# A change to a kernel

A Trainium2 kernel in raw Bass. Each change is traced through the code before it is run; then its result is given, and at the end why.

## The inputs

From the reference program:

~~~python
D_MODEL = 1024
BATCH = 1
SEQ = 128
DEPTH = 1
DEC_BATCH = 1
DEC_SEQ = 512
PAST_LEN = 128
GRID_W = 64
N_HEADS = 8
N_KV_HEADS = 2
GROUP = N_HEADS // N_KV_HEADS
HEAD_DIM = 64
ATTN_WIDTH = N_HEADS * HEAD_DIM
KV_WIDTH = N_KV_HEADS * HEAD_DIM
WINDOW = 128
BLOCK = 128
ROPE_THETA = 10000.0
AXIS_DIM = HEAD_DIM // 2
AXIS_FREQS = AXIS_DIM // 2
CONV_CH = D_MODEL - ATTN_WIDTH
CONV_K = 31
CONV_PAD = CONV_K // 2
IN_WIDTH = ATTN_WIDTH + 2 * KV_WIDTH + 2 * CONV_CH
MIX_WIDTH = ATTN_WIDTH + CONV_CH
N_KEYS = 128
N_EXPERTS = N_KEYS * N_KEYS
PEER_HEADS = 8
PEER_QDIM = 256
PEER_HALF = PEER_QDIM // 2
PEER_TOPK = 16
PEER_TOKEN_BLOCK = 128
EPS = 1e-6
kernel_name = "hybrid_dit_swa_conformer_peer_step"
_drawn_inputs = setup_inputs
def setup_inputs(seed: int = 0) -> dict:
    key = jax.random.key(seed)
    ks = jax.random.split(key, 24)
    f = jnp.float32
    n = lambda k, shape, s: jax.random.normal(k, shape, f) * s
    return {
        "x_prompt": n(ks[0], (BATCH, SEQ, D_MODEL), 1.0),
        "x_sample": n(ks[1], (DEC_BATCH, DEC_SEQ, D_MODEL), 1.0),
        "cache_k": n(ks[2], (DEC_BATCH, DEPTH, PAST_LEN, N_KV_HEADS, HEAD_DIM), 1.0),
        "cache_v": n(ks[3], (DEC_BATCH, DEPTH, PAST_LEN, N_KV_HEADS, HEAD_DIM), 1.0),
        "c": n(ks[4], (DEC_BATCH, D_MODEL), 1.0),
        "c_ctx": n(ks[5], (D_MODEL,), 1.0),
        "norm1": 1.0 + n(ks[6], (DEPTH, D_MODEL), 0.01),
        "norm2": 1.0 + n(ks[7], (DEPTH, D_MODEL), 0.01),
        "w_ada": n(ks[8], (DEPTH, D_MODEL, 6 * D_MODEL), 0.5 * D_MODEL ** -0.5),
        "b_ada": n(ks[9], (DEPTH, 6 * D_MODEL), 0.02),
        "w_in": n(ks[10], (DEPTH, D_MODEL, IN_WIDTH), D_MODEL ** -0.5),
        "w_out": n(ks[11], (DEPTH, MIX_WIDTH, D_MODEL), MIX_WIDTH ** -0.5),
        "q_norm": 1.0 + n(ks[12], (DEPTH, HEAD_DIM), 0.01),
        "k_norm": 1.0 + n(ks[13], (DEPTH, HEAD_DIM), 0.01),
        "attn_sink": n(ks[14], (DEPTH, N_HEADS), 0.5),
        "conv_dw": n(ks[15], (DEPTH, CONV_K, CONV_CH), CONV_K ** -0.5),
        "conv_dw_b": n(ks[16], (DEPTH, CONV_CH), 0.02),
        "conv_ln_g": 1.0 + n(ks[17], (DEPTH, CONV_CH), 0.01),
        "conv_ln_b": n(ks[18], (DEPTH, CONV_CH), 0.02),
        "conv_pw": n(ks[19], (DEPTH, CONV_CH, CONV_CH), CONV_CH ** -0.5),
        "peer_wq": n(ks[20], (DEPTH, D_MODEL, PEER_HEADS * PEER_QDIM), D_MODEL ** -0.5),
        "peer_keys": n(ks[21], (DEPTH, PEER_HEADS, 2, N_KEYS, PEER_HALF), PEER_HALF ** -0.5),
        "peer_u": n(ks[22], (DEPTH, N_EXPERTS, D_MODEL), D_MODEL ** -0.5),
        "peer_v": n(ks[23], (DEPTH, N_EXPERTS, D_MODEL), 1.0),
    }
def setup_inputs(seed=0):
    import zlib
    import numpy as np
    out = dict(_drawn_inputs(seed))
    spreads = {}
    factors = {'cache_k': 3.197,
     'cache_v': 11.356,
     'norm1': 5.718,
     'norm2': 11.131,
     'q_norm': 8.0,
     'k_norm': 5.518,
     'attn_sink': 8.0,
     'conv_dw_b': 4.348,
     'conv_ln_g': 36.58,
     'conv_ln_b': 17.754}
    for name, (base, spread) in spreads.items():
        noise = np.random.default_rng([zlib.crc32(name.encode()), seed]).standard_normal(out[name].shape)
        drawn = base * np.exp(spread * noise) if base else spread * noise
        out[name] = __import__('jax').numpy.asarray(drawn.astype(out[name].dtype))
    for name, factor in factors.items():
        out[name] = (out[name] * factor).astype(out[name].dtype)
    return out
~~~

## The kernel

This version passes the check below. Parts that the changes do not touch are left out, as marked.

~~~python
from contextlib import ExitStack
import concourse.bass as bass
from concourse import mybir
F32 = mybir.dt.float32
F32R = mybir.dt.float32r
BF16 = mybir.dt.bfloat16
U32 = mybir.dt.uint32
ACT = mybir.ActivationFunctionType
ALU = mybir.AluOpType
AX_X = mybir.AxisListType.X
P = 128
D = 1024
# ... lines 13 to 15 left out
TILES = N // P
TP = TILES - 1
ORDER = (4, 3, 2, 1, 0)
N_GATHER = 2
N_DENSE = TILES - N_GATHER
ND = N_DENSE * P
HEADS, KV, HD = 8, 2, 64
# ... lines 23 to 28 left out
PH = 8
SB = 2 * PH
TOP = 16
SLOTS = PH * TOP
KEYS = 128
# ... lines 34 to 81 left out
COLS = 32
M_SH1, M_SC1, M_G1, M_SH2, M_SC2, M_G2 = (8 * i for i in range(6))
GSTEPS = SLOTS // 16
NUMBER_STEPS = 2 + len(ID_RUNS)
HEAD_STEPS = 2 * 5 * TILES + len(RUNS) + 5 * TILES + 2
TOP_STEPS = 2 * 5 * TILES + len(RUNS) + 4 * TILES
N_SUMMED = TILES - N_GATHER
GR = 4
GB = 16
JB = 8
STEPS = KEYS // JB
# ... lines 93 to 98 stand in the diff
        if t == TP:
            spans, m0 = [(0, True, TP, 1)], 2
        elif t == 0:
            spans, m0 = [(0, True, 0, 2), (2, False, 0, 1)], 2
        elif t == T_L // P - 1:
            spans, m0 = [(0, False, 0, 1), (1, True, t - 1, 2)], 0
        else:
            spans, m0 = [(0, True, t - 1, 3), (3, False, 0, 1)], 1
        units.append((t, pair, spans, m0, sum(s[3] for s in spans)))
    return units
UNITS = attention_units()
# ... lines 110 to 112 left out
def build(nc, x_in, wblk, vecs, consts, kctx, vctx, keys, table, ublk, vtab, y_out, o_k, o_v):
    ctx = ExitStack()
    with ctx:
        def sb(name, shape, dt=F32):
            return ctx.enter_context(nc.sbuf_tensor(name, shape, dt))
        def sem(name):
            return ctx.enter_context(nc.semaphore(name))
# ... lines 120 to 128 left out
        gw = sb("gw", [P, TILES, SLOTS])
# ... lines 130 to 140 left out
        eT = sb("eT", [P, ND], U32)
        e1T, e2T, gT = (sb(n, [P, ND]) for n in ("e1T", "e2T", "gT"))
        slab = sb("slab", [P, 38400])
        def view(c0, *shape):
            n = 1
            for k in shape:
                n *= k
            flat = slab[:, c0:c0 + n]
            names = "abcd"[:len(shape)]
            if len(shape) == 1:
                return flat
            return flat.rearrange(f"p ({' '.join(names)}) -> p {' '.join(names)}", **dict(zip(names, shape)))
# ... lines 153 to 177 left out
        best, besti = view(21504, TILES, 2, TOP), view(21664, TILES, 2, TOP).bitcast(U32)
        scr = view(25344, 2, TILES, P)
        best_less = view(19776, TILES)
        hit_early, hit_late = view(13824, TILES, N_EARLY, EARLY), view(14624, TILES, CAND, EARLY)
        place_early, place_late = (view(c0, TILES * EARLY * n // 2).bitcast(BF16).rearrange("p (t n k) -> p t n k", t=TILES, n=n)
                                   for c0, n in ((22784, N_EARLY), (23184, CAND)))
        half_early, half_late = view(22784, TILES, EARLY, N_EARLY // 2), view(23184, TILES, EARLY, CAND // 2)
        cand, cand2, eid = view(17824, TILES, CAND), view(18080, TILES, CAND), view(35456, TILES, CAND)
        last_early, last_late = view(35712, N_GATHER, N_EARLY, EARLY), view(36032, N_GATHER, CAND, EARLY)
        half_last_early, half_last_late = view(37312, N_GATHER, EARLY, N_EARLY // 2), view(37472, N_GATHER, EARLY, CAND // 2)
# ... lines 188 to 195 stand in the diff
        rows = view(11264, GR, 2 * D)
        gin = view(33792, 2, NG, QUAD * TG)
        wgt = view(36864, 4, ND)
        slab_at = nc.lookup_mloc(slab).addr
        def split(name, c0, shape):
            return nc.alloc_sbuf_tensor_at(name, shape, F32R, offset=slab_at + 4 * c0)
        whi, uhi, vhi = split("whi", 0, [P, 2, ND]), split("uhi", 768, [P, 2, DC, P]), split("vhi", 3072, [P, 2, D])
# ... lines 203 to 208 stand in the diff
        def bank(b, n=1):
            return psum[:, b:b + n, :].rearrange("p a n -> p (a n)")
        ld_vec = sem("ld_vec"); ld_x = sem("ld_x"); ld_con = sem("ld_con"); ld_sel = sem("ld_sel"); ld_key = sem("ld_key"); cond_zero = sem("cond_zero"); ones_set = sem("ones_set"); cond_set = sem("cond_set")
        mod_set = sem("mod_set"); row_copied = sem("row_copied"); ada_tp = sem("ada_tp"); blk_done = sem("blk_done")
        squares = sem("squares"); sums = sem("sums"); sums_read = sem("sums_read"); inverse = sem("inverse"); root = sem("root"); piled = sem("piled"); x_squared = sem("x_squared")
        scaled = sem("scaled"); h_ready = sem("h_ready"); lin_act = sem("lin_act"); lin_dve = sem("lin_dve"); spread = sem("spread")
        znorm = sem("znorm"); rd_set = sem("rd_set"); root_summed = sem("root_summed"); root_inverse = sem("root_inverse"); rooted = sem("rooted"); rot_done = sem("rot_done"); rot_read = sem("rot_read"); qk_ready = sem("qk_ready"); sc_done = sem("sc_done")
        sc_read = sem("sc_read"); mx_ready = sem("mx_ready"); ex_done = sem("ex_done"); p_ready = sem("p_ready"); tp_done = sem("tp_done")
        tp_read = sem("tp_read"); pv_done = sem("pv_done"); attn_ready = sem("attn_ready"); conv_step = sem("conv_step")
        centred = sem("centred"); yscaled = sem("yscaled"); y_ready = sem("y_ready"); sk_done = sem("sk_done"); sk_read = sem("sk_read")
        slot_summed = sem("slot_summed"); less_set = sem("less_set"); exped = sem("exped"); picked = sem("picked"); found = sem("found"); looked = sem("looked")
        ranked = sem("ranked"); folded = sem("folded"); number_step = sem("number_step"); valued = sem("valued"); valued_early = sem("valued_early"); folded_early = sem("folded_early"); h2_tp = sem("h2_tp"); xg_ready = sem("xg_ready"); shift_laid = sem("shift_laid"); q_scaled = sem("q_scaled"); q_shift = sem("q_shift"); mix_hi = sem("mix_hi"); mix_lo = sem("mix_lo"); out_hi = sem("out_hi"); out_lo = sem("out_lo")
# ... lines 221 to 227 stand in the diff
        summed = sem("summed"); evacuated = sem("evacuated"); fin_tp = sem("fin_tp"); fin_read = sem("fin_read"); stored = sem("stored")
        kv_stored = sem("kv_stored")
        lead_in = [sem(f"lead_in{i}") for i in range(N_LEAD)]
        ring_in = [sem(f"ring_in{i}") for i in range(RING)]
        u_in, v_in, g_in, g_out = ([sem(f"{n}{i}") for i in range(2)] for n in ("u_in", "v_in", "g_in", "g_out"))
        row_in = [sem(f"row_in{i}") for i in range(GR)]
        block = ctx.enter_context(nc.Block())
        def V(col, n=1):
            return vec[:, col:col + n]
        ident = con[:, C_ID:C_ID + P]
        lin, stat = (bank(0, 2), bank(2, 2)), bank(4, 2)
        def g_group(b):
            per = P // TG
            return ORDER[N_GATHER + b // per] * per + b % per
        def token_of(b):
            return g_group(b * 4 // TG) * TG + b * 4 % TG
        def hot_a_split(b):
            return 1 if b % 4 == 3 else 2
        def final_src(k):
            return accs[k][:, 0, :] if k < N_GATHER else rows[:, k - N_GATHER, 0:D]
        @block.sync
        def _(sp):
            def load(blk, n):
                def one(j, i=None):
                    at = blk + j
                    src = wblk[at] if i is None else wblk[bass.ds(i * RING + at, 1)].rearrange("a p c n -> (a p) c n")
                    sp.wait_ge(blk_done, at - RING + 1 if i is None else i * RING + (at - RING + 1))
                    sp.dma_start(ring[:, at % RING], src).then_inc(ring_in[at % RING], 16)
                whole = n // RING
                with sp.Fori(0, whole) as i:
# ... lines 258 to 261 left out
            sp.dma_start(vec[:], vecs).then_inc(ld_vec, 16)
            sp.dma_start(lead[0], wblk[0]).then_inc(lead_in[0], 16)
            sp.dma_start(x[:], x_in).then_inc(ld_x, 16)
            sp.dma_start(con[:, 0:C_ROT], consts[:, 0:C_ROT]).then_inc(ld_sel, 16)
            for j in range(1, N_LEAD):
                sp.dma_start(lead[j], wblk[j]).then_inc(lead_in[j], 16)
            sp.wait_ge(blk_done, ADA_G)
            for at in range(N_LEAD, N_LEAD + RING):
                sp.dma_start(ring[:, at % RING], wblk[at]).then_inc(ring_in[at % RING], 16)
            for dst, src in ((con[:, C_ROT:], consts[:, C_ROT:]), (kc, kctx), (vc, vctx)):
                sp.dma_start(dst, src).then_inc(ld_con, 16)
            load(N_LEAD + RING, S_OUT - N_LEAD - RING)
            sp.dma_start(keyT, keys).then_inc(ld_key, 16)
            load(S_OUT, S_END - S_OUT)
            vv = vtab.rearrange("(i j two) n -> j i (two n)", i=KEYS, two=2)
            def u_pair(b, r):
                sp.dma_start(uraw[:, b].rearrange("p two c n -> p (two c n)"), ublk[r].rearrange("a p n -> (a p) n")).then_inc(u_in[b], 16)
            def v_pair(b, r):
                sp.dma_start(vraw[:, b].rearrange("p two n -> p (two n)"), vv[r].rearrange("a i n -> (a i) n")).then_inc(v_in[b], 16)
            def weights_quad(b, r):
                sp.dma_start(gin[:, b].rearrange("p g m -> p (g m)"), g_dram[r].rearrange("a i g m -> (a i) (g m)")).then_inc(g_in[b], 16)
# ... lines 283 to 298 stand in the diff
            def group_out(b, q0, q1, done):
                sp.dma_start(g_dram[q0:q1, :, g_group(b), :].rearrange("q i m -> i q m"),
                             gbuf[:, b % 2].rearrange("p k t -> p (k t)").rearrange("p (q m) -> p q m", m=QUAD * TG)[:, q0:q1, :]).then_inc(done, 16)
            quads = KEYS // QUAD
# ... lines 303 to 321 stand in the diff
                load_quad(2 * i + 1, 1)
                load_quad(2 * i + 2, 0)
            load_quad(quads - 1, 1, True)
            for k in range(TILES):
                t = ORDER[k]
                sp.wait_ge(fin_read, DC * (k + 1))
                sp.dma_start(y_out[:, :, t * P:(t + 1) * P], x[:, :, t * P:(t + 1) * P]).then_inc(stored, 16)
            sp.wait_ge(stored, 16 * TILES)
        @block.tensor
        def _(pe):
# ... lines 332 to 338 left out
            def ada(seq, b, j0=0, j1=ADA_G):
                for j in range(j0, j1):
                    w = weights(seq + j - j0)
                    for c in range(DC):
                        at = COLS * (c % 4)
                        last = pe.matmul(psum[at:at + COLS, b, j * P:(j + 1) * P], scond[:, c, :], w[:, c, :], start=(c < 4), stop=(c >= DC - 4))
# ... lines 345 to 359 left out
            def linear(dst, w, src, chunks=DC, p0=T_L, fresh=None):
                for c in range(chunks):
                    if fresh is not None:
                        pe.wait_ge(h_ready, fresh + c + 1)
# ... lines 364 to 471 left out
            def score(un):
# ... lines 473 to 475 left out
                for cc in range(2):
# ... lines 477 to 479 left out
                    for at, own, t0, m in spans:
                        for g in range(KV):
                            part = slice(HD * g, HD * g + HD)
# ... lines 483 to 591 left out
            def query_blocks(i, first):
                for j in range(2 if first else 0, RING):
                    pe.wait_ge(lin_act, N_IN + N_PW + j - 1 if first else i * RING + (N_IN + N_PW + j - 1))
# ... lines 595 to 615 left out
            pe.wait_ge(h2_tok, 2 * N_GATHER)
            for k in range(N_DENSE):
                pe.wait_ge(picked, 1)
                pe.wait_ge(dense_looked, 2 * (k + 1))
                pe.wait_ge(slot_summed, 1 + N_SUMMED * (PH - 1))
                pe.transpose(psum[:, k, 0:P], ef[:, N_GATHER + k, :], ident)
                pe.transpose(psum[:, k, P:2 * P], gw[:, N_GATHER + k, :], ident).then_inc(by_slot, 1)
            pe.wait_ge(mod_set, GROUPS1 + 1 + N_MID)
            early = [(n, c, k) for n in range(2) for c in range(DC) for k in range(3)]
            for b in range(ND // 4):
# ... lines 626 to 628 left out
                if b >= 4:
                    pe.wait_ge(g_laid, b - 3)
                for m in range(4):
                    last = pe.matmul(psum[:, 4 + b % 4, m * P:(m + 1) * P], hot_a[:, b % 4, m, :], hot_b[:, b % 4, m, :], start=True, stop=True)
                last.then_inc(g_made, 1)
                if b == ND // 8:
                    pe.wait_ge(slot_set, N_DENSE)
                    pe.wait_ge(hsplit, 2)
                    pe.wait_ge(ulo_set, 2)
                if b >= ND // 8:
                    n, c, k = early[b - ND // 8]
                    w, m = ((uhi[:, n], hhi), (uhi[:, n], hlo), (ulo[:, n], hhi))[k]
                    last = pe.matmul(psum[:, n, 0:ND], w[:, c, :], m[:, c, :], start=(c == 0 and k == 0), stop=(c == DC - 1 and k == 2))
                    if c == DC - 1 and k == 2:
                        last.then_inc(act_done, 1)
            def activations(n, jj):
                b = jj % 2
                pe.wait_ge(uhi_set, n + 1)
                pe.wait_ge(ulo_set, n + 1)
                pe.wait_ge(gel_set, n - 1)
                m_ = 0
                for c in range(DC):
                    for w, m in ((uhi[:, b], hhi), (uhi[:, b], hlo), (ulo[:, jj % 4], hhi)):
                        last = pe.matmul(psum[:, b, 0:ND], w[:, c, :], m[:, c, :], start=(m_ == 0), stop=(m_ == 3 * DC - 1))
                        m_ += 1
                last.then_inc(act_done, 1)
            def outputs(n, jj, start, stop):
                b, r = jj % 2, jj % 4
                for s_ in (whi_set, wlo_set, vhi_set, vlo_set):
                    pe.wait_ge(s_, n + 1)
                for t in range(N_DENSE):
                    part = slice(t * P, (t + 1) * P)
                    for half in range(2):
                        cols = slice(512 * half, 512 * (half + 1))
# ... lines 663 to 674 stand in the diff
                    outputs(i * JB + (jj - 1), jj - 1, False, False)
            outputs(KEYS - 1, JB - 1, False, True)
            for k in range(TILES):
                if k < N_GATHER:
                    pe.wait_ge(summed, k + 1)
                else:
                    pe.wait_ge(evacuated, k - N_GATHER + 1)
                for half in range(2):
                    if k:
                        pe.wait_ge(fin_read, DC * (k - 1) + 4 * half + 4)
                    for c in range(4):
                        last = pe.transpose(psum[:, half, c * P:(c + 1) * P], final_src(k)[:, (4 * half + c) * P:(4 * half + c + 1) * P], ident)
                    last.then_inc(fin_tp, 1)
        @block.scalar
        def _(act):
            def add_shift(half, col, chunks=range(DC)):
                for c in chunks:
                    act.wait_ge(scaled, DC * half + c + 1)
# ... lines 693 to 702 left out
            def copy_rows(done, dst, b):
                act.wait_ge(blk_done, done)
                act.copy(dst, psum[:, b, :]).then_inc(row_copied, 1)
# ... lines 706 to 714 left out
            for b, (kind, c) in enumerate(IN_KINDS):
                act.wait_ge(blk_done, in_done(b))
                src = lin[b % 2][:, 0:N]
                if kind == "v":
                    act.copy(vtok.rearrange("p t n -> p (t n)"), src).then_inc(lin_act, 1)
# ... lines 720 to 804 left out
            def finish_query(j):
                act.wait_ge(blk_done, S_WQ + j + 1)
                act.copy(qshift[:, j, :], lin[j][:, N:N + 2]).then_inc(q_shift, 1)
# ... lines 808 to 816 left out
            act.copy(hhi[:], h[:, :, 0:ND]).then_inc(hsplit, 1)
            def query(b):
# ... lines 819 to 821 left out
                act.copy(q[:, b % RING, :], lin[b % 2][:, 0:N]).then_inc(lin_act, 1)
# ... lines 823 to 849 left out
            for k in range(N_GATHER):
                for half in range(2):
                    act.wait_ge(h2_tp, 2 * k + half + 1)
                    act.copy(h2tok[:, k, 512 * half:512 * (half + 1)], psum[:, 2 * k + half, :]).then_inc(h2_tok, 1)
# ... lines 854 to 857 left out
            weights_of(PH - 1)
            copy_rows(S_ADA3 + 2 * ADA_G, modrow[2][:, 1], 5)
            def u_lead(n, jj, first=False):
                act.wait_ge(u_in[jj // 2 % 2], n * 4 - 4 * (jj % 4) + 16)
                if not (first and jj < 2):
                    act.wait_ge(act_done, n - 1)
                act.copy(uhi[:, jj % 2], uraw[:, jj // 2 % 2, jj % 2]).then_inc(uhi_set, 1)
            act.wait_ge(hsplit, 2)
            for n in range(2):
                u_lead(n, n, True)
            for k in range(N_DENSE):
                t = ORDER[N_GATHER + k]
                act.wait_ge(by_slot, k + 1)
                act.copy(eT[:, t * P:(t + 1) * P], psum[:, k, 0:P]).then_inc(slot_number, 1)
                act.copy(gT[:, t * P:(t + 1) * P], psum[:, k, P:2 * P])
                act.activation(gnT[:, t * P:(t + 1) * P], psum[:, k, P:2 * P], ACT.Copy, scale=-1.0).then_inc(slot_set, 1)
            def distance(b):
                if b % (P // 4) == 0:
                    act.wait_ge(halves_set, b * 4 // P + 1)
                col = token_of(b) + 3
                act.activation(away[:, b % 4, :], con[:, C_IOTA:C_IOTA + KEYS], ACT.Abs, bias=e2T[:, col:col + 1], scale=-1.0).then_inc(away_set, 1)
            def hot_row(b):
                col = token_of(b) + 3
                act.wait_ge(away_set, b + 1)
                if b >= 4:
# ... lines 883 to 888 stand in the diff
            for b in range(2):
                hot_row(b)
            for b in range(ND // 4):
                if b + 3 < ND // 4:
                    distance(b + 3)
                if b + 2 < ND // 4:
                    hot_row(b + 2)
                group, m = divmod(b, TG // 4)
# ... lines 897 to 913 stand in the diff
            def coefficients(n, jj, static=False):
                for e in range(2):
                    at = 2 * (jj % JB) + e
                    act.wait_ge(dots, 2 * n + (e + 1))
                    act.activation(ge[:, at:at + 1], av[:, at:at + 1], ACT.Gelu).then_inc(gelued, 1)
# ... lines 919 to 930 stand in the diff
                coefficients(jj, jj, True)
            with act.Fori(1, STEPS - 1) as i:
                for jj in range(JB):
                    v_lead(i * JB + jj, jj)
                    u_lead(i * JB + (jj + 1), jj + 1)
                    gelu(i * JB + jj, jj)
                    w_lead(i * JB + jj, jj)
                    coefficients(i * JB + jj, jj)
            for jj in range(JB):
                n = KEYS - JB + jj
                v_lead(n, jj)
                if jj + 1 < JB:
                    u_lead(n + 1, jj + 1)
                gelu(n, jj)
                w_lead(n, jj)
                coefficients(n, jj, True)
            for t in range(N_DENSE):
                k = N_GATHER + t
                act.wait_ge(out_done, KEYS)
                act.wait_ge(summed, N_GATHER)
                act.copy(final_src(k), bank(2 + 2 * ORDER[k], 2)).then_inc(evacuated, 1)
        @block.vector
        def _(v):
            steps = [0]
            def step(ins):
                steps[0] += 1
                return ins.then_inc(dve_step, 1)
            def settle():
                v.wait_ge(dve_step, steps[0])
            def read_mod(k, b, n, col):
                v.wait_ge(ada_tp, GROUPS1 - 1 + k)
                bias = V(V_BADA + col, n).unsqueeze(2).broadcast_to([P, n, 2])
                v.tensor_tensor(mod[:, col:col + n, :], psum[:, b, 0:2 * n].rearrange("p (c k) -> p c k", k=2), bias, ALU.add).then_inc(mod_set, 1)
# ... lines 964 to 969 left out
            def inverse_mean(k, r, src, width):
                v.wait_ge(sums, k)
                v.tensor_scalar(r, src, 1.0 / width, EPS, ALU.mult, ALU.add).then_inc(sums_read, 1)
                v.wait_ge(sums_read, k)
                v.reciprocal(r, r).then_inc(inverse, 1)
            def read_pair(g):
# ... lines 976 to 978 left out
                v.tensor_tensor(mod[:, 0:2 * DC, :].rearrange("p (s c) k -> p s c k", s=2)[:, :, pair, :],
                                psum[:, TURN_BANK[g], 2 * ADA_G * g:2 * ADA_G * (g + 1)].rearrange("p (s c k) -> p s c k", s=2, c=2), bias, ALU.add).then_inc(mod_set, 1)
# ... lines 981 to 984 left out
            def rms_scale(half, root_k, chunks=range(DC)):
                v.wait_ge(root, root_k)
                for c in chunks:
                    v.scalar_tensor_tensor(out=h[:, c, 0:T_L], in0=x[:, c, 0:T_L], scalar=gain[:, half, 0, c:c + 1], in1=rb[:, 0:T_L],
                                           op0=ALU.mult, op1=ALU.mult)
                    v.scalar_tensor_tensor(out=h[:, c, T_L:N], in0=x[:, c, T_L:N], scalar=gain[:, half, 1, c:c + 1], in1=rb[:, T_L:N],
                                           op0=ALU.mult, op1=ALU.mult).then_inc(scaled, 1)
            def taps(c, k0, k1):
                for k in range(k0, k1):
# ... lines 994 to 1000 left out
                    else:
                        v.wait_ge(conv_step, TAP_OPS * c + k - 1)
                        ins = v.scalar_tensor_tensor(out=dst, in0=src, scalar=w, in1=dst, op0=ALU.mult, op1=ALU.add)
# ... lines 1004 to 1255 left out
            def tried_numbers(k):
                t = N_GATHER + k
                for hit, place, n in ((hit_early, place_early, N_EARLY), (hit_late, place_late, CAND)):
                    v.tensor_tensor(hit[:, t], place[:, t], eid[:, t, 0:n].unsqueeze(2).broadcast_to([P, n, EARLY]), ALU.mult).then_inc(tried, 1)
            def dense_numbers(k):
                t = N_GATHER + k
                for part, hit in enumerate((hit_early, hit_late)):
                    at = (PH - 1) * TOP + EARLY * part
                    v.wait_ge(tried, 2 * k + part + 1)
                    v.tensor_reduce(ef[:, t, at:at + EARLY], hit[:, t].rearrange("p n k -> p k n"), AX_X, ALU.add).then_inc(dense_looked, 1)
            def u_rest(n, jj):
                v.wait_ge(uhi_set, n + 1)
                v.tensor_tensor(ulo[:, jj % 4], uraw[:, jj // 2 % 2, jj % 2], uhi[:, jj % 2].bitcast(F32), ALU.subtract).then_inc(ulo_set, 1)
            exh = ex.rearrange("p t h k -> p (t h) k")
            v.wait_ge(found, 2 * PH)
            v.wait_ge(number_step, PH * NUMBER_STEPS)
            v.wait_ge(looked, 2 * (PH - 1))
            v.wait_ge(slot_summed, 1 + N_SUMMED * (PH - 1))
            tried_numbers(0)
            v.wait_ge(exped, PH)
            step(v.reciprocal(den[:], den[:]))
            dense_numbers(0)
            tried_numbers(1)
            settle()
            v.tensor_tensor(gw[:].rearrange("p t (h k) -> p (t h) k", h=PH), exh, den[:].unsqueeze(2).broadcast_to([P, TILES * PH, TOP]), ALU.mult)\
                .then_inc(picked, 1)
            dense_numbers(1)
            tried_numbers(2)
            read_mod(2 + N_MID, 6, N_ADA3, M_G2)
            dense_numbers(2)
            for k in range(N_DENSE):
# ... lines 1287 to 1297 stand in the diff
                for b in range(k * P // 4, (k + 1) * P // 4):
                    if b >= 4:
                        v.wait_ge(g_made, b - 3)
                    for m in range(3):
                        col = token_of(b) + m
                        v.tensor_scalar(hot_b[:, b % 4, m, :], con[:, C_IOTA:C_IOTA + KEYS], e2T[:, col:col + 1], gT[:, col:col + 1],
                                        ALU.is_equal, ALU.mult)
                    m0 = hot_a_split(b)
                    col, wide = token_of(b) + m0, [P, 4 - m0, KEYS]
                    v.tensor_tensor(hot_a[:, b % 4, m0:4, :], con[:, C_IOTA:C_IOTA + KEYS].unsqueeze(1).broadcast_to(wide),
                                    e1T[:, col:col + 4 - m0].unsqueeze(2).broadcast_to(wide), ALU.is_equal).then_inc(hot_b_set, 1)
                if k == 0:
                    v.wait_ge(folded_early, PH)
                    v.wait_ge(folded, N_GATHER * PH)
                    for part, half in enumerate((half_last_early, half_last_late)):
                        at = (PH - 1) * TOP + EARLY * part
                        v.tensor_reduce(ef[:, 0:N_GATHER, at:at + EARLY], half, AX_X, ALU.add).then_inc(looked, 1)
                    v.wait_ge(looked, 2 * PH)
                    step(v.tensor_copy(idxu[:, 0:N_GATHER], ef[:, 0:N_GATHER]))
# ... lines 1317 to 1319 left out
            v.wait_ge(h2_tok, 2 * N_GATHER)
            def w_rest(n, jj):
                v.wait_ge(whi_set, n + 1)
                v.wait_ge(w_set, n + 1)
                v.tensor_tensor(wlo[:, jj % 4, :], wgt[:, jj % 4, :], whi[:, jj % 2, :].bitcast(F32), ALU.subtract).then_inc(wlo_set, 1)
            def v_rest(n, jj):
                v.wait_ge(vhi_set, n + 1)
                v.tensor_tensor(vlo[:, jj % 4, :], vraw[:, jj // 2 % 2, jj % 2, :], vhi[:, jj % 2, :].bitcast(F32), ALU.subtract).then_inc(vlo_set, 1)
            def weigh(n, jj):
                v.wait_ge(gel_set, n + 1)
                v.wait_ge(g_in[jj // QUAD], 2 * n - 2 * jj + 16)
                m = jj % QUAD
                wb = wgt[:, jj % 4, :].rearrange("p (g t) -> p g t", t=TG)
                v.tensor_tensor(wb, wb, gin[:, jj // QUAD, :, m * TG:(m + 1) * TG], ALU.mult).then_inc(w_set, 1)
            def dot(n, jj, k, e):
                sl = 2 * jj + e
# ... lines 1336 to 1365 stand in the diff
                    expert_step(GSTEPS, 1, fresh=True)
                with v.Fori(k * GSTEPS + 1, (k + 1) * GSTEPS - k) as i:
                    expert_step(i, k)
            expert_step(STEPS - 1, N_GATHER - 1, False, True)
            v.wait_ge(row_used, N_GATHER * SLOTS)
            for k in range(N_GATHER):
                v.tensor_tensor(accs[k][:, 0, :], accs[k][:, 0, :], accs[k][:, 1, :], ALU.add).then_inc(summed, 1)
            for k in range(TILES):
                t = ORDER[k]
                for c in range(DC):
# ... lines 1376 to 1378 left out
                    v.scalar_tensor_tensor(out=xc, in0=psum[:, c // 4, (c % 4) * P:(c % 4 + 1) * P], scalar=mod[:, M_G2 + c, int(t == TP):int(t == TP) + 1],
                                           in1=xc, op0=ALU.mult, op1=ALU.add).then_inc(fin_read, 1)
        @block.gpsimd
        def _(pool):
            pool.memset(scond[:], 0.0).then_inc(cond_zero, 1)
            pool.memset(ones[:], 1.0).then_inc(ones_set, 1)
            def look_up(i, order, hit_early, hit_late, half_early, half_late):
# ... lines 1386 to 1390 left out
                pool.tensor_scalar(bestf[:, :, 0, :], bestf[:, :, 0, :], float(KEYS), None, ALU.mult).then_inc(number_step, 1)
# ... lines 1392 to 1404 left out
                part = slice(0, len(order))
                each = [P, len(order), N_EARLY, EARLY]
                pool.tensor_tensor(hit_early[:, part], place_early[:, part], eid[:, part, 0:N_EARLY].unsqueeze(3).broadcast_to(each), ALU.mult).then_inc(valued_early, 1)
                for k, t in enumerate(order):
                    pool.tensor_tensor(hit_late[:, t], place_late[:, t], eid[:, t, :].unsqueeze(2).broadcast_to([P, CAND, EARLY]), ALU.mult).then_inc(valued, 1)
                    if t < N_GATHER:
                        pool.wait_ge(valued, i * TILES + (k + 1))
                        pool.tensor_tensor(half_late[:, t].rearrange("p k n -> p n k"), hit_late[:, t, 0:CAND // 2], hit_late[:, t, CAND // 2:CAND], ALU.add).then_inc(folded, 1)
                pool.wait_ge(valued_early, i + 1)
                pool.tensor_tensor(half_early[:, 0:N_GATHER].rearrange("p t k n -> p t n k"), hit_early[:, 0:N_GATHER, 0:N_EARLY // 2],
                                   hit_early[:, 0:N_GATHER, N_EARLY // 2:], ALU.add).then_inc(folded_early, 1)
            pool.wait_ge(hsplit, 1)
            pool.tensor_tensor(hlo[:], h[:, :, 0:ND], hhi[:].bitcast(F32), ALU.subtract).then_inc(hsplit, 1)
# ... lines 1418 to 1421 left out
            def fetch_pair(n, jj, copies, static=False, wait=True):
                q_ = jj % JB
                half = q_ // 4
                if q_ % 4 == 0:
                    pool.tensor_copy(ixr[:, half, :], idxf[:, 2 * n:2 * n + 8] if static else idxf[:, bass.ds(2 * n, 8)]).then_inc(ix_copied, 1)
                    pool.wait_ge(ix_copied, copies)
                for e in range(2):
                    sl = 2 * q_ + e
                    if wait:
                        pool.wait_ge(row_used, 2 * n + (e + 1 - GR))
                    pool.sem_inc(paced_pool, 1)
                    pool.indirect_dma_start(out=rows[:, sl % GR, :], out_offset=None, in_=table,
                                            in_offset=bass.IndirectOffsetOnAxis(ap=ixr[:, half, sl % 8:sl % 8 + 1], axis=0)).then_inc(row_in[sl % GR], 16)
            pool.wait_ge(row_copied, (N_ADA1 + N_ADA2 + N_ADA3) // ADA_G)
            pool.wait_ge(ada_tp, GROUPS1 + 1 + N_MID)
            pool.wait_ge(hsplit, 2)
            pool.wait_ge(h2_tok, 2 * N_GATHER)
# ... lines 1439 to 1557 left out
~~~

## The check

Each version is built for the chip and then run in the instruction-level simulator with its race detector on. The run must end, and the outputs must be finite and agree with the reference within bounds. A version can fail by a data race, a semaphore race, a deadlock, NaN or inf, wrong values, a read of memory that it has not written, or a refusal by the build. The simulator fills memory that was never written with NaN and refuses most reads of bytes that still belong to an earlier tile. The race detector takes semaphore waits and drains, with what follows from them, as order. Queue order serves between TensorE's matmuls and transposes, except in the row-tile case below; on another engine it does not order a compute instruction's write after an earlier compute instruction's read, whatever the distance. It also counts as data races, when nothing orders them, two engines on one PSUM bank and 32-partition quadrant, reads included; two matmuls from different row tiles of one tiling mode into one bank and quadrant; and two Pool instructions in which different Q7 cores both read or both write the same 16 partitions, the cores being counted from each operand's start partition. A wait on an engine's compute instruction covers its earlier compute instructions. Most reads of SBUF or PSUM bytes last written under another tensor's name are refused, padding included.

## Change 1, to the kernel above

~~~diff
--- before.py
+++ after.py
@@ -93,6 +93,7 @@
 TG = 32
 NG = ND // TG
 QUAD = 4
+GELU_AT = 84
 def attention_units():
     units = []
     for t, pair in ((TP, 0), (0, 0), (TP, 1), (0, 1), *((t, pair) for t in range(1, T_L // P) for pair in range(QC // 2))):
@@ -188,8 +189,9 @@
         ex = view(18608, TILES, PH, TOP)
         count = view(19248, CAND * EARLY // 2).bitcast(BF16).rearrange("p (n k) -> p n k", n=CAND)
         accs = (view(9216, 2, D), view(23552, 2, D))
-        e1u, e2u = (view(33792 + n, ND).bitcast(U32) for n in (0, ND))
-        gnT, away = view(34560, ND), view(34944, 4, KEYS)
+        e1u, e2u = (view(n, P).bitcast(U32) for n in (0, P))
+        gnT, away = view(38016, ND), view(256, 4, KEYS)
+        v_raw0 = view(35584, D)
         hot_a, hot_b = view(9216, 4, 4, P), view(3072, 4, 4, P)
         gbuf = view(19456, 2, KEYS, TG)
         uraw, vraw = view(5120, 2, 2, DC, P), view(19456, 2, 2, D)
@@ -203,6 +205,7 @@
         ulo, vlo, wlo = split("ulo", 5120, [P, 4, DC, P]), split("vlo", 19456, [P, 4, D]), split("wlo", 36864, [P, 4, ND])
         mhi, mlo = split("mhi", 19824, [P, DC, N]), split("mlo", 11904, [P, DC, N])
         ohi, olo = split("ohi", 24944, [P, 2, DC, P]), split("olo", 36352, [P, 2, DC, P])
+        vlo0 = split("vlo0", 35584, [P, D])
         hhi, hlo = split("hhi", 27648, [P, DC, ND]), split("hlo", 30720, [P, DC, ND])
         g_dram = nc.dram_tensor("g_dram", [KEYS // QUAD, P, NG, QUAD * TG], F32).ap()
         psum = ctx.enter_context(nc.psum_tensor("psum", [P, 8, 512], F32))
@@ -221,7 +224,7 @@
         h2_tok = sem("h2_tok"); dve_step = sem("dve_step"); topk_step = sem("topk_step"); paced = sem("paced")
         paced_pool = sem("paced_pool"); by_slot = sem("by_slot"); slot_number = sem("slot_number"); slot_set = sem("slot_set"); tried = sem("tried"); dense_looked = sem("dense_looked"); halves_set = sem("halves_set")
         hot_a_set = sem("hot_a_set"); hot_b_set = sem("hot_b_set"); hot_c_set = sem("hot_c_set"); away_set = sem("away_set")
-        g_made = sem("g_made"); g_first = sem("g_first"); g_laid = sem("g_laid"); hsplit = sem("hsplit"); uhi_set = sem("uhi_set"); ulo_set = sem("ulo_set")
+        g_made = sem("g_made"); v_first = sem("v_first"); w_first = sem("w_first"); whi_first = sem("whi_first"); wlo_first = sem("wlo_first"); quad_in = [sem("quad_in0"), sem("quad_in1")]; g_laid = sem("g_laid"); hsplit = sem("hsplit"); uhi_set = sem("uhi_set"); ulo_set = sem("ulo_set")
         vhi_set = sem("vhi_set"); vlo_set = sem("vlo_set"); act_done = sem("act_done"); gel_set = sem("gel_set"); w_set = sem("w_set")
         whi_set = sem("whi_set"); wlo_set = sem("wlo_set"); out_done = sem("out_done"); row_used = sem("row_used")
         ix_copied = sem("ix_copied"); dots = sem("dots"); gelued = sem("gelued"); coef = sem("coef");
@@ -283,16 +286,15 @@
             def block(r):
                 return slice(r, r + 1) if isinstance(r, int) else bass.ds(r, 1)
             def load_quad(q_, odd, last=False, first=False):
-                sp.wait_ge(act_done, 4 * q_ - 2)
-                u_pair(0, block(2 * q_))
+                if not first:
+                    sp.wait_ge(act_done, 4 * q_ - 2)
+                    u_pair(0, block(2 * q_))
                 sp.wait_ge(out_done, 4 * q_ - 2)
                 v_pair(0, block(2 * q_))
                 sp.wait_ge(act_done, 4 * q_)
                 u_pair(1, block(2 * q_ + 1))
                 if not last:
                     sp.wait_ge(w_set, 4 * q_)
-                    if first:
-                        sp.wait_ge(g_out[1], 16 * (NG // 2))
                     weights_quad(1 - odd, block(q_ + 1))
                 sp.wait_ge(out_done, 4 * q_)
                 v_pair(1, block(2 * q_ + 1))
@@ -303,19 +305,24 @@
             sp.wait_ge(blk_done, S_END)
             for b in range(2):
                 u_pair(b, slice(b, b + 1))
+            sp.wait_ge(folded_early, PH)
+            sp.wait_ge(folded, N_GATHER * PH)
+            sp.dma_start(v_raw0, vv[0:1].rearrange("a i n -> (a i) n")[:, 0:D]).then_inc(v_first, 16)
             for b in range(NG - 1):
                 sp.wait_ge(g_laid, 8 * (b + 1))
                 group_out(b, 0, quads, g_out[b % 2])
+                sp.dma_start(gin[:, 0, g_group(b), :], gbuf[:, b % 2, 0:QUAD, :].rearrange("p k t -> p (k t)")).then_inc(quad_in[b % 2], 16)
+            sp.wait_ge(g_out[0], 16 * (NG // 2))
+            sp.wait_ge(quad_in[0], 16 * (NG // 2))
+            sp.dma_start(vraw[:, 0, 1, :], vv[0:1].rearrange("a i n -> (a i) n")[:, D:2 * D]).then_inc(v_in[0], 16)
             sp.wait_ge(g_laid, ND // 4)
-            group_out(NG - 1, 0, 2, g_first)
-            sp.wait_ge(g_out[0], 16 * (NG // 2))
-            v_pair(0, slice(0, 1))
-            sp.wait_ge(g_out[1], 16 * (NG // 2 - 1))
-            sp.wait_ge(g_first, 16)
-            weights_quad(0, slice(0, 1))
+            group_out(NG - 1, 0, quads, g_out[1])
             v_pair(1, slice(1, 2))
+            sp.wait_ge(act_done, 2)
+            u_pair(0, slice(2, 3))
+            sp.wait_ge(out_done, 1)
+            sp.wait_ge(g_out[1], 16 * (NG // 2))
             weights_quad(1, slice(1, 2))
-            group_out(NG - 1, 2, quads, g_out[1])
             load_quad(1, 1, first=True)
             load_quad(2, 0)
             with sp.Fori(1, (quads - 2) // 2) as i:
@@ -663,12 +670,29 @@
                         for k, (w, m) in enumerate(((whi[:, b], vhi[:, b]), (whi[:, b], vlo[:, r]), (wlo[:, r], vhi[:, b]))):
                             last = pe.matmul(psum[:, 2 + 2 * t + half, :], w[:, part], m[:, cols], start=start and k == 0, stop=stop and k == 2)
                 last.then_inc(out_done, 1)
+            def first_outputs(t):
+                part = slice(t * P, (t + 1) * P)
+                for half in range(2):
+                    cols = slice(512 * half, 512 * (half + 1))
+                    for k, (w, m) in enumerate(((whi[:, 0], vhi[:, 0]), (whi[:, 0], vlo0), (wlo[:, 0], vhi[:, 0]))):
+                        last = pe.matmul(psum[:, 2 + 2 * t + half, :], w[:, part], m[:, cols], start=k == 0, stop=False)
+                return last
+            pe.wait_ge(vhi_set, 1)
+            pe.wait_ge(vlo_set, 1)
+            pe.wait_ge(whi_first, 1)
+            pe.wait_ge(wlo_first, 1)
+            pe.wait_ge(g_laid, ND // 4 - 2)
+            first_outputs(1)
             pe.wait_ge(g_laid, ND // 4)
+            first_outputs(2)
+            pe.wait_ge(whi_set, 1)
+            pe.wait_ge(wlo_set, 1)
+            first_outputs(0).then_inc(out_done, 1)
             for jj in range(JB):
                 if jj >= 2:
                     activations(jj, jj)
-                if jj:
-                    outputs(jj - 1, jj - 1, jj == 1, False)
+                if jj >= 2:
+                    outputs(jj - 1, jj - 1, False, False)
             with pe.Fori(1, STEPS) as i:
                 for jj in range(JB):
                     activations(i * JB + jj, jj)
@@ -883,6 +907,15 @@
                     act.wait_ge(g_made, b - 3)
                 act.activation(hot_b[:, b % 4, 3, :], away[:, b % 4, :], ACT.Relu, bias=gT[:, col:col + 1], scale=gnT[:, col:col + 1])\
                     .then_inc(hot_c_set, 1)
+            gwf = gw[:].rearrange("p t s -> p (t s)")
+            def v_lead(n, jj, first=False):
+                act.wait_ge(v_in[jj // 2 % 2], n * 4 - 4 * (jj % 4) + 16)
+                if not (first and jj < 2):
+                    act.wait_ge(out_done, n - 1)
+                act.copy(vhi[:, jj % 2, :], vraw[:, jj // 2 % 2, jj % 2, :]).then_inc(vhi_set, 1)
+            def gelu(n, jj):
+                act.wait_ge(act_done, n + 1)
+                act.activation(wgt[:, jj % 4, :], psum[:, jj % 2, 0:ND], ACT.Gelu).then_inc(gel_set, 1)
             act.wait_ge(slot_set, N_DENSE)
             for b in range(3):
                 distance(b)
@@ -897,17 +930,22 @@
                 act.wait_ge(g_made, b + 1)
                 if m == 0 and group >= 2:
                     act.wait_ge(g_out[group % 2], 16 * (group // 2))
+                    act.wait_ge(quad_in[group % 2], 16 * (group // 2))
                 act.copy(gbuf[:, group % 2, :, 4 * m:4 * m + 4],
                          psum[:, 4 + b % 4, :].rearrange("p (t k) -> p k t", t=4)).then_inc(g_laid, 1)
-            gwf = gw[:].rearrange("p t s -> p (t s)")
-            def v_lead(n, jj, first=False):
-                act.wait_ge(v_in[jj // 2 % 2], n * 4 - 4 * (jj % 4) + 16)
-                if not (first and jj < 2):
-                    act.wait_ge(out_done, n - 1)
-                act.copy(vhi[:, jj % 2, :], vraw[:, jj // 2 % 2, jj % 2, :]).then_inc(vhi_set, 1)
-            def gelu(n, jj):
-                act.wait_ge(act_done, n + 1)
-                act.activation(wgt[:, jj % 4, :], psum[:, jj % 2, 0:ND], ACT.Gelu).then_inc(gel_set, 1)
+                if b == GELU_AT:
+                    gelu(0, 0)
+                elif b == ND // 4 - 3:
+                    act.wait_ge(v_first, 16)
+                    act.copy(vhi[:, 0, :], v_raw0).then_inc(vhi_set, 1)
+                elif b == ND // 4 - 2:
+                    act.wait_ge(w_first, 1)
+                    act.copy(whi[:, 0, P:ND], wgt[:, 0, P:ND]).then_inc(whi_first, 1)
+            act.wait_ge(g_laid, ND // 4)
+            act.copy(gin[:, 0, g_group(NG - 1), :].rearrange("p (k t) -> p k t", t=TG), gbuf[:, (NG - 1) % 2, 0:QUAD, :]).then_inc(g_in[0], 16)
+            gelu(1, 1)
+            act.wait_ge(w_set, 1)
+            act.copy(whi[:, 0, 0:P], wgt[:, 0, 0:P]).then_inc(whi_set, 1)
             def w_lead(n, jj):
                 act.wait_ge(w_set, n + 1)
                 act.copy(whi[:, jj % 2, :], wgt[:, jj % 4, :]).then_inc(whi_set, 1)
@@ -919,12 +957,10 @@
                     act.wait_ge(gelued, 2 * n + (e + 1))
                     g_col = slice(2 * n + e, 2 * n + e + 1) if static else bass.ds(2 * n + e, 1)
                     act.activation(cf[:, at:at + 1], gwf[:, g_col], ACT.Copy, scale=ge[:, at:at + 1]).then_inc(coef, 1)
-            for jj in range(JB):
-                if jj < 2:
-                    gelu(jj, jj)
+            coefficients(0, 0, True)
+            for jj in range(1, JB):
                 v_lead(jj, jj, True)
-                if jj:
-                    u_lead(jj + 1, jj + 1)
+                u_lead(jj + 1, jj + 1)
                 if jj >= 2:
                     gelu(jj, jj)
                 w_lead(jj, jj)
@@ -1287,11 +1323,11 @@
                 t = ORDER[N_GATHER + k]
                 part = slice(t * P, (t + 1) * P)
                 v.wait_ge(slot_number, k + 1)
-                step(v.tensor_scalar(e1u[:, part], eT[:, part], 7, None, ALU.logical_shift_right))
-                step(v.tensor_scalar(e2u[:, part], eT[:, part], KEYS - 1, None, ALU.bitwise_and))
+                step(v.tensor_scalar(e1u[:], eT[:, part], 7, None, ALU.logical_shift_right))
+                step(v.tensor_scalar(e2u[:], eT[:, part], KEYS - 1, None, ALU.bitwise_and))
                 settle()
-                step(v.tensor_copy(e1T[:, part], e1u[:, part]))
-                step(v.tensor_copy(e2T[:, part], e2u[:, part]))
+                step(v.tensor_copy(e1T[:, part], e1u[:]))
+                step(v.tensor_copy(e2T[:, part], e2u[:]))
                 settle()
                 v.sem_inc(halves_set, 1)
                 v.wait_ge(slot_set, k + 1)
@@ -1336,30 +1372,52 @@
                 v.wait_ge(row_in[sl % GR], 8 * n - 8 * (jj % (GR // 2)) + 16)
                 v.scalar_tensor_tensor(out=rows[:, sl % GR, 0:D], in0=rows[:, sl % GR, 0:D], scalar=1.0, in1=h2tok[:, k, :],
                                        op0=ALU.mult, op1=ALU.mult, accum_out=av[:, sl:sl + 1]).then_inc(dots, 1)
-            def add_row(n, jj, k, e, first=False, fresh=False):
+            def add_row(n, jj, k, e, fresh=False):
                 sl = 2 * jj + e
                 v.wait_ge(coef, 2 * n + (e + 1))
                 if fresh:
                     v.tensor_scalar(accs[k][:, e, :], rows[:, sl % GR, D:2 * D], cf[:, sl:sl + 1], None, ALU.mult).then_inc(row_used, 1)
                     return
-                if not first:
-                    v.wait_ge(row_used, 2 * n + e)
+                v.wait_ge(row_used, 2 * n + e)
                 v.scalar_tensor_tensor(out=accs[k][:, e, :], in0=rows[:, sl % GR, D:2 * D], scalar=cf[:, sl:sl + 1], in1=accs[k][:, e, :],
                                        op0=ALU.mult, op1=ALU.add).then_inc(row_used, 1)
+            def first_block():
+                wb = wgt[:, 0, :].rearrange("p (g t) -> p g t", t=TG)
+                per = P // TG
+                v.wait_ge(gel_set, 1)
+                v.wait_ge(quad_in[0], 16 * (NG // 2))
+                v.wait_ge(quad_in[1], 16 * (NG // 2 - 1))
+                v.tensor_tensor(wb[:, per:], wb[:, per:], gin[:, 0, per:, 0:TG], ALU.mult).then_inc(w_first, 1)
+                dot(0, 0, 0, 0)
+                v.wait_ge(vhi_set, 1)
+                v.tensor_tensor(vlo0[:], v_raw0, vhi[:, 0, :].bitcast(F32), ALU.subtract).then_inc(vlo_set, 1)
+                v.wait_ge(whi_first, 1)
+                v.wait_ge(w_first, 1)
+                v.tensor_tensor(wlo[:, 0, P:ND], wgt[:, 0, P:ND], whi[:, 0, P:ND].bitcast(F32), ALU.subtract).then_inc(wlo_first, 1)
+                v.wait_ge(g_in[0], 16)
+                v.tensor_tensor(wb[:, 0:per], wb[:, 0:per], gin[:, 0, 0:per, 0:TG], ALU.mult).then_inc(w_set, 1)
+                dot(0, 0, 0, 1)
+                v.wait_ge(whi_set, 1)
+                v.wait_ge(w_set, 1)
+                v.tensor_tensor(wlo[:, 0, 0:P], wgt[:, 0, 0:P], whi[:, 0, 0:P].bitcast(F32), ALU.subtract).then_inc(wlo_set, 1)
+                v.wait_ge(g_made, ND // 4)
+                for e in range(2):
+                    add_row(0, 0, 0, e, fresh=True)
             def expert_step(i, k, first=False, last=False, fresh=False):
-                for jj in range(JB):
+                if first:
+                    first_block()
+                for jj in range(int(first), JB):
                     n = i * JB + jj
                     v_rest(n, jj)
-                    if not (last and jj == JB - 1 or first and jj == 0):
+                    if not (last and jj == JB - 1):
                         u_rest(n + 1, (jj + 1) % JB)
                     weigh(n, jj)
                     dot(n, jj, k, 0)
                     w_rest(n, jj)
                     dot(n, jj, k, 1)
                     for e in range(2):
-                        add_row(n, jj, k, e, first and jj == 0 and e == 0, fresh and jj == 0)
-            v.wait_ge(g_made, ND // 4)
-            expert_step(0, 0, True, fresh=True)
+                        add_row(n, jj, k, e, fresh=fresh and jj == 0)
+            expert_step(0, 0, True)
             for k in range(N_GATHER):
                 if k == 1:
                     v.wait_ge(g_out[1], 16 * (NG // 2))
~~~

### Trace

1. Hunks in order.
- `GELU_AT = 84` is added.
- `e1u`/`e2u` shrink to slab columns 0..128 and 128..256. `gnT` moves to 38016..38400 and `away` to 256..768. `v_raw0` is new at 35584..36608.
- `vlo0` is a split tensor over the same bytes as `v_raw0`.
- `g_first` goes. `v_first`, `w_first`, `whi_first`, `wlo_first` and `quad_in[2]` come.
- SP: `load_quad(first)` drops its first u load. An early DMA fills `v_raw0`. Each group's first quad goes gbuf to `gin[:, 0]`, and `vraw[:, 0, 1]` is loaded alone. The last group goes out whole.
- PE: `first_outputs` runs on tiles 1, 2, 0 (banks 4-5, 6-7, 2-3).
- ACT: gelu, vhi and whi of block 0 move into the batch loop. A gbuf to gin copy is added for the last group.
- DVE: e1u/e2u indexing changes, `first_block` is added, and `add_row`/`expert_step` are simplified.

2. Constants: ND = 384, ND // 4 = 96 batches, NG = 12, TILES = 5. `g_group` gives b 0..3 → 8..11, b 4..7 → 4..7, b 8..11 → 0..3. `place_early` spans 22784..23184, so TILES * EARLY * N_EARLY // 2 fits 400. `hit_early` spans 13824..14624, so N_EARLY * EARLY fits 160. With TOP = 16 in an early and a late part, EARLY = 8 and N_EARLY = 20. CAND is the 16-candidate count, 50, so `cand` takes 250 of its 256 columns.

3. Banks of the first outputs. Batch b uses bank 4 + b % 4, so 92..95 use 4, 5, 6, 7. `first_outputs(1)` writes 4 and 5 after `pe.wait_ge(g_laid, ND // 4 - 2)`, which is 94: ACT has read batches 92 and 93. `first_outputs(2)` writes 6 and 7 after g_laid 96. `first_outputs(0)` writes 2 and 3, whose older by_slot data was read before slot_set reached 3. Each bank gets one start per half at k == 0, and the Trainium skill's zero region is one bank per written quadrant, so no open group is cleared. This closes.

4. Is act_done 1 reachable at b = 84? `early` has 48 entries from b = 48. The 24th is at b = 71 and the 48th at b = 95. gelu(0,0) reads bank 0 after act_done 1, while the matmuls then running write bank 1. wgt slot 0 is 36864..37248, below half_last_early at 37312. No clash with that tenant.

5. vhi slot 0 is 3072..4096, hot_b slots 0 and 1. Their last batches are 92 and 93, and the copy at b = 93 follows `g_made` >= 94. whi[:, 0, P:ND] is 128..384: e2u, plus away slot 0. away slot 0 was last read by hot_row(92), and g_made 95 covers it through hot_c_set as PE consumes it. e2u was last read before the third halves_set, awaited at b = 64. These close. Older tenants of 0..768 and 38016..38400 would be partly in lines left out.

6. Is gin[:, 0] complete at its reads? `quad_in[0]` >= 96 covers SP groups 0, 2, ..., 10. `quad_in[1]` >= 80 covers 1, 3, 5, 7, 9. gin groups 4..11 are SP groups 0..7, so they are present. The last SP group, 11 → gin group 3, is copied by ACT with g_in[0] += 16, and DVE waits `g_in[0], 16` before `wb[:, 0:per]`. Later, weigh(4) with jj // 4 = 1 needs g_in[1] >= 16. Block 1 needs g_in[0] >= 2 - 2 + 16. Counts hold.

7. gbuf reuse: group 10 is the last user of gbuf 0 (19456..23552). `vraw[:, 0, 1]` (20480..21504) and v_pair(1) (21504..23552) follow g_out[0] 96 and quad_in[0] 96. v_lead(1,1) needs v_in[0] >= 16, which one DMA gives. For gbuf 1, ACT waits on both g_out and quad_in. This closes.

8. Is there a cycle? ACT at b = 94 waits w_first. DVE needs gel_set 1 (b = 84), quad_in from g_laid 88 and 80, and g_made up to 92 in its batch loop. None needs ACT past b = 93. The dot at slots 0 and 1 needs Pool rows, which wait on nothing of this block. `coefficients(0, 0)` follows dots 2 and DVE then waits coef. SP at `out_done` 1 waits on PE, which needs whi_set and wlo_set; neither needs g_in[1]. No deadlock is found.

9. Who used 35584..36608 before the early DMA `sp.dma_start(v_raw0, ...)`? `last_early` is 35712..36032, `last_late` is 36032..36832, and `eid = view(35456, TILES, CAND)` is 35456..35706. Pool writes and reads the first two. SP waits `folded_early, PH` and `folded, N_GATHER * PH`, so Pool's multiplies and folds are finished: a wait on the later Pool instruction covers the earlier ones. Pool's eid reads are covered too.

10. eid has a second reader. DVE's `tried_numbers(k)` reads `eid[:, t, 0:n]` for t = N_GATHER + k = 2, 3, 4. Those are columns 35556..35606, 35606..35656 and 35656..35706. The DMA writes from 35584, so it covers the end of tile 2 and all of tiles 3 and 4. Does any SP wait follow these reads? SP's preceding waits are `blk_done` S_END and the two fold counts. None is on `tried`, `dense_looked`, `picked` or `by_slot`. `group_out`'s g_laid waits would imply them through by_slot and slot_set, but the new DMA precedes the first of those in SP's queue.

11. Can the fold counts imply the DVE reads indirectly? DVE starts tried_numbers after `number_step, PH * NUMBER_STEPS`, that is, after Pool has finished eid of the last head. Pool then goes on to its own last multiplies and folds. The printed tail of look_up waits only on `valued` and `valued_early`, Pool's own semaphores. DVE's tiles 3 and 4 stand behind `exped, PH`, the reciprocal and dense_numbers, so nothing printed holds Pool back for them. Lines 1392 to 1404 are left out. The only printed consumer of `tried` is DVE's dense_numbers.

12. Can `blk_done` S_END imply them? It comes from PE's last weight blocks. DVE's read_mod for M_G2 comes after tried_numbers(2) and waits ada_tp, which is downstream of those blocks. The dependence runs from blocks to DVE, not back. PE waits on `picked` and dense_looked only in the by_slot loop, after its block work. So the DMA write and the DVE reads of 35584..35706 have no order.

13. Was this place protected before? gin slot 1 (35328..36864) was first written by `weights_quad(1, slice(1, 2))`, after g_laid 96, hence after by_slot and dense_looked. The hazard comes from moving a write of those bytes ahead of g_laid.

14. Remaining places. `u_pair(0, slice(2, 3))` waits act_done 2, so ulo slots 0 and 1 are spent. `weights_quad(1, ...)` overwrites vlo0 only after out_done 1. accs[0] over hot_a is written after g_made 96. e1u/e2u are reused per k after settle. All close.

15. Weighing: the first fault met is the early `v_raw0` DMA against DVE's eid reads in tried_numbers, a write after a read between SP's DMA and VectorE with only Pool's folds awaited. A detector working on order reports it whatever the timing. If timing let the DMA win, the expert numbers would also be corrupt, but the race comes first. The residual doubt is an unseen wait in Pool's omitted lines. The forecast is a data race.

Verdict before the run: it fails with a data race (chance of passing: 22 in 100).

### Result

The version failed with a data race.

~~~text
RaceCondition: Single-core race (core 0)
WRITE(slab) without proper synchronization with prior op READ(slab) which is DVE instruction #1115, but this WRITE is only synchronized with DVE instructions through #1113. The current op is SDMA packets on HWDGE queue of SP (qSPDynamicHW) engines 0,1,2,3,4,5,6,7,8,9,10,11,12,13,14,15 (#99 on engine 0).
Prior Instruction I-7243 : DVE TensorTensor out=[dt.float32@slab_set+15424:[[38400, 128], [1, 400]]] in=[dt.bfloat16@slab_set+47168:[[76800, 128], [1, 400]], dt.float32@slab_set+35556:[[38400, 128], [1, 50], [0, 8]]] op=AluOpType.mult  update:S[tried]++1
Current Instruction I-194 :  SP DMACopy wait:S[folded]>=16 out=[dt.float32@slab_set+35584:[[38400, 128], [1, 1024]]] in=[dt.float32@vtab_set:[[131072, 128], [1, 1024]]] queue=qSPDynamicHW mode=Copy oob_is_err=True cce_op=AluOpType.bypass single_packet=False ant_dge_precooked=True  update:S[v_first]+=16
~~~

## Trying a fix

Step 10 of the trace found this fault. The message's WRITE is the `v_raw0` DMA into columns 35584..36608; its READ, DVE #1115, is `tried_numbers(0)` reading `eid` at 35556 into `hit_late` tile 2 (15424). SP's fold waits cover DVE only through #1113.

~~~diff
--- before.py
+++ after.py
@@ -308,4 +308,5 @@
             sp.wait_ge(folded_early, PH)
             sp.wait_ge(folded, N_GATHER * PH)
+            sp.wait_ge(tried, 2 * N_DENSE)
             sp.dma_start(v_raw0, vv[0:1].rearrange("a i n -> (a i) n")[:, 0:D]).then_inc(v_first, 16)
             for b in range(NG - 1):
~~~

Each of the three `tried_numbers` calls adds 2 to `tried`, so a wait for 6 puts all DVE reads of `eid` before the DMA, and the Pool waits stay. The DVE work up to `tried_numbers(2)` needs no later SP transfer, so no cycle should arise. What remains is a hidden race of an older tenant under the moved `away`, `gnT`, `e1u` or `gin`, whose lines are partly left out; the printed orders all close. Chance of passing: 82 in 100.

The patched version passed the check.

The run confirms that a wait for all six `tried` increments closes the race and makes no deadlock; the patched version was not run on a chip. The patch cures the fault: it orders exactly the missing DVE reads before the load. It gives up the overlap of the `v_raw0` load with DVE's work up to the end of `tried_numbers(2)`, which takes in the reciprocal, the `gw` product and `dense_numbers(0)` and `dense_numbers(1)` as well as those multiplies; the load can still overlap `dense_numbers(2)`. The printed lines show no other place to mend.

## Why change 1 failed

The deciding rule is the check's: a write needs a semaphore order after an earlier read on another engine, and a wait on Pool's folds does not supply one for DVE. In the version before, these bytes were first overwritten by `weights_quad(1, slice(1, 2))`, after `g_laid`; that count leads back through `slot_set` and `by_slot` to PE's wait on `dense_looked`. The Trainium skill, in "Trainium Architecture — The Big Picture", calls unsynchronised concurrent access to the same memory a real hazard, so a chip could get wrong expert numbers if the load wins; not run.

The trace in hindsight. Steps 9 to 12 decided it, by listing the readers of the bytes under `v_raw0` and finding no wait that covers DVE. Step 13 named the old protection correctly. Two side statements are false. Step 1 says that whi of block 0 moves into the batch loop; only its columns `P:ND` do, and columns `0:P` are copied after the loop. Step 3: "2 and 3, whose older by_slot data"; `by_slot` uses banks 0, 1 and 2, while bank 3 last held the h2_tp data, whose ACT copy is counted by `h2_tok`. Step 11 leaned on Pool lines left out; the message settles that they give no order for #1115. Step 5 left older tenants of 0..768 and 38016..38400 to lines left out; the patched version passing shows no fault there in the simulator.

To carry over. When a load into reused SBUF is moved earlier, list the reads and writes of the old tenant on every engine and check that a wait, direct or through other waits, covers each; here Pool's fold counts covered Pool but not DVE's reads of `eid`.
